# A change to a kernel

A Trainium2 kernel in Tile. Each change is traced through the code before it is run; then its result is given, and at the end why.

## The inputs

From the reference program:

~~~python
D_MODEL = 1024
BATCH = 1
SEQ = 1024
DEPTH = 1
DEC_BATCH = 8
DEC_SEQ = 1
PAST_LEN = 4096
PAGE_SIZE = 128
N_HEADS_A = 8
HEAD_DIM_A = 64
D_ATTN = N_HEADS_A * HEAD_DIM_A
DILATED_PATTERNS = ((128, 1), (512, 4), (2048, 16))
MAX_WINDOW = 2048
NUM_BUCKETS = 32
MAX_DISTANCE = 2048
N_HEADS_B = 16
HEAD_DIM_B = 64
D_INNER = N_HEADS_B * HEAD_DIM_B
N_SSM_GROUPS = 2
HEADS_PER_GROUP = N_HEADS_B // N_SSM_GROUPS
D_STATE = 128
CONV_WIDTH = 4
SSD_CHUNK = 128
D_XBC = D_INNER + 2 * N_SSM_GROUPS * D_STATE
D_MIX = D_ATTN + D_INNER
D_IN_PROJ = 3 * D_ATTN + D_INNER + D_XBC + N_HEADS_B
N_MEM = 256
N_HEADS_X = 4
HEAD_DIM_X = D_MODEL // N_HEADS_X
D_FF = ((8 * D_MODEL // 3 + 127) // 128) * 128
EPS = 1e-6
NEG_INF = -1e30
kernel_name = "hymba_dilated_ssd_macaron_step"
~~~

The reference program's inputs, by name, type and shape:

~~~text
x_prompt: float32 [1, 1024, 1024]
x_sample: float32 [8, 1, 1024]
cache_win_k: float32 [1, 8, 2048, 8, 64]
cache_win_v: float32 [1, 8, 2048, 8, 64]
cache_conv: float32 [1, 8, 3, 1536]
state_ssm: float32 [1, 8, 16, 64, 128]
cache_mem_k: float32 [1, 8, 256, 4, 256]
cache_mem_v: float32 [1, 8, 256, 4, 256]
mem_prompt: float32 [1, 256, 1024]
rel_bias: float32 [32, 8]
g_ffn1: float32 [1, 1024]
w1_gate: float32 [1, 1024, 2816]
w1_up: float32 [1, 1024, 2816]
w1_down: float32 [1, 2816, 1024]
g_mix: float32 [1, 1024]
w_in: float32 [1, 1024, 4112]
conv_w: float32 [1, 4, 1536]
conv_b: float32 [1, 1536]
dt_bias: float32 [1, 16]
a_log: float32 [1, 16]
d_skip: float32 [1, 16]
g_ssm: float32 [1, 1024]
w_out: float32 [1, 1536, 1024]
g_mem: float32 [1, 1024]
w_ck: float32 [1, 1024, 1024]
w_cv: float32 [1, 1024, 1024]
g_cross: float32 [1, 1024]
w_cq: float32 [1, 1024, 1024]
w_co: float32 [1, 1024, 1024]
g_ffn2: float32 [1, 1024]
w2_gate: float32 [1, 1024, 2816]
w2_up: float32 [1, 1024, 2816]
w2_down: float32 [1, 2816, 1024]
g_final: float32 [1024]
~~~

## The kernel

This version passes the check below. Parts that the changes do not touch are left out, as marked.

~~~python
import math
from contextlib import ExitStack, nullcontext
import numpy as np
import concourse.bass as bass
import concourse.tile as tile
from concourse import mybir
from concourse._compat import with_exitstack
F32 = mybir.dt.float32
F32R = mybir.dt.float32r
I32 = mybir.dt.int32
AF = mybir.ActivationFunctionType
OP = mybir.AluOpType
# ... lines 13 to 16 left out
T = SEQ + NDEC
DM = 1024
DFF = 2816
KD = DM // 128
EPS = 1e-6
NEG = -1e30
TGS = ((0, 344), (344, 344), (688, 344))
NTT = SEQ // 128
PA = 388
GR = ((0, PA), (PA, PA), (2 * PA, T - 2 * PA))
# ... lines 27 to 29 left out
FACTOR_ENG = "PPPPDDPPPPPPDP"
# ... lines 31 to 38 left out
def _shape_constants():
# ... lines 40 to 43 left out
    one = (np.arange(32)[:, None] == _bucket(d)[None]) & (c > 0)[None]
# ... lines 45 to 50 left out
    row = np.arange(128)
# ... lines 52 to 58 left out
def tile_step(ctx, tc, a, o):
# ... lines 60 to 67 left out
    st = {}
    def phase(es, side="left", **pools):
        for key, bufs in pools.items():
            st["n"] = st.get("n", 0) + 1
            st[key] = es.enter_context(tc.tile_pool(name=f"{key}{st['n']}", bufs=bufs, side=side, reuse_waits="tile"))
# ... lines 73 to 75 left out
        tag, bufs = (("x1", 4), ("x1", 4), ("x2", 2), ("x3", 2))[k // 2]
# ... lines 77 to 83 left out
    sq_, acc_, g1_, u1_ = ring("tu", 4, PA), ring("ts", 3, PA), ring("tg", 2, PA), ring("tv", 2, 344)
    ip = sq_(128).bitcast(I32)
    nc.gpsimd.iota(ip, pattern=[[1, 128]], base=0, channel_multiplier=-1)
    ident = cp.tile([128, 128], F32, name="ident")
    nc.vector.tensor_scalar(ident, ip, 0.0, None, op0=OP.is_equal)
    triu = cp.tile([128, 128], F32, name="triu")
    nc.vector.tensor_scalar(triu, ip, 0.0, None, op0=OP.is_ge)
    one_d = cp.tile([128, 1], F32, name="one_d")
    nc.vector.memset(one_d, 1.0 / DM)
    one_g = cp.tile([128, 1], F32, name="one_g")
    nc.vector.memset(one_g, 1.0 / 512)
# ... lines 95 to 97 left out
    def PT(name="pt"):
        return pp.tile([128, 4, 128], F32, name=name, tag="t", bufs=2)
    def PO(name="po"):
        return pp.tile([128, 512], F32, name=name, tag="o", bufs=1)
    pair = ExitStack()
    def banks(shape, bufs):
        pair.close()
        st["n"] = st.get("n", 0) + 1
        st["pair"] = pair.enter_context(tc.tile_pool(name=f"pair{st['n']}", bufs=bufs, space=PSUM, reuse_waits="tile"))
        st["shape"], st["bufs"] = shape, bufs
# ... lines 108 to 110 left out
    banks((128, 512), 2)
    flat = lambda p: p.rearrange("p a b -> p (a b)")
    cols = {name: i * 8 for i, name in enumerate(ROWS[:6])}
    cols["g_final"] = 108
    vin = sq_(128)[:116]
    nc.scalar.dma_start(vin, a["rows"])
    gv = cp.tile([128, 116], F32, name="gv")
    pv = PT("pv")
    nc.tensor.transpose(pv[:, 0, :116], vin, ident[:116, :116])
# ... lines 120 to 123 left out
    def rstd(out, ms):
        pn, n = out.shape
        v, y, w = (cp.tile([128, 12], F32, name=nm, tag=nm, bufs=4)[:pn, :n] for nm in ("rs_v", "rs_y", "rs_w"))
        nc.vector.tensor_scalar(v, ms, EPS, None, op0=OP.add)
        nc.vector.tensor_scalar(w.bitcast(I32), v.bitcast(I32), 1, None, op0=OP.logical_shift_right)
        nc.vector.tensor_scalar(y.bitcast(I32), w.bitcast(I32), -1.0, float(0x5f3759df), op0=OP.mult, op1=OP.add)
        for i in range(3):
# ... lines 131 to 137 stand in the diff
        pf = flat(PT("prow"))
        for j in range(parts):
            q = min(j * w, n - w)
# ... lines 141 to 150 stand in the diff
    def norm(g, **kw):
        return {"g": g, "xh": [A(f"xh{k}") for k in range(KD)], "xl": [A(f"xl{k}") for k in range(KD)], **kw}
    def nstat(N, x, k, ti, eng=nc.gpsimd):
        t0, n = N["groups"][ti]
        s = slice(t0, t0 + n)
        acc = N["acc"][ti]
        q = N["sq"](n) if k else acc
        nc.scalar.activation(q, x[k][:, s], AF.Square)
# ... lines 159 to 165 stand in the diff
        nc.vector.scalar_tensor_tensor(l, x[k][:, s], g, h.bitcast(F32), op0=OP.mult, op1=OP.subtract)
    def wt(name, dt):
        return wp.tile([128, 1024], dt, name=name, tag="w", bufs=4)
    def wload(src, dve=0, dst=None):
        raw = wp.tile([128, 1040], F32, name="wr", tag="wr", bufs=2)
# ... lines 171 to 175 left out
        hi, lo = dst or (wt(nm, F32R) for nm in ("wh", "wl"))
        nc.scalar.copy(hi[:, :w], raw[:, :w])
# ... lines 178 to 192 left out
    P0, P1, R = (slice(t0, t0 + n) for t0, n in GR)
    NR = GR[2][1]
    MATS = ("B11", "B21", "B22", "T2", "T3", "T1", "T4")
    def pair_of(q, name, n):
        return tuple(q.tile([128, n], F32R, name=name + i) for i in "hl")
    def put(dst, src, eng):
        nc.scalar.copy(dst[0], src)
        eng.tensor_sub(dst[1], src, dst[0].bitcast(F32))
    def factors(es, side, F, names):
        phase(es, side, fr=1)
        for nm in names:
            n, w = (KD, NR) if nm == "R" else (KD // 2, PA)
            F[nm] = [pair_of(st["fr"], f"{nm}{k}", w) for k in range(n)]
# ... lines 206 to 232 stand in the diff
            normed(b, x, g, r, k, R)
            put(F["R"][k], b, nc.gpsimd if k % 2 else nc.vector)
    SUMS = {"S1": ("A21", "A22", OP.add), "S2": ("S1", "A11", OP.subtract), "S3": ("A11", "A21", OP.subtract),
            "S4": ("A12", "S2", OP.subtract)}
    def two(n):
        t = wt("fw", F32R)
        return t[:, :n], t[:, n:2 * n]
    def split(hl, src, like=lambda t: t, eng=None):
        hi, lo = like(hl[0]), like(hl[1])
        if not eng:
            st["turn"] = not st.get("turn")
            eng = nc.vector if st["turn"] else nc.gpsimd
        nc.scalar.copy(hi, src)
        eng.tensor_sub(lo, src, hi.bitcast(F32))
# ... lines 247 to 249 left out
        st["load"] = nc.sync.dma_start(t if len(src.shape) == 2 else t.rearrange("p (k c) -> p k c", c=src.shape[2]), src).ins
        return t
    def three(ps, w, j, v, start, stop):
        js = slice(j * 128, (j + 1) * 128)
        for i, (l, m) in enumerate(((w[0], v[0]), (w[0], v[1]), (w[1], v[0]))):
# ... lines 255 to 261 stand in the diff
            if not m:
                return wt("fs", F32)
            if not held:
                held.append(rp.tile([128, T], F32, name="fs", tag="r"))
            return held[0]
        sets = [[PD("fb") for _ in range(3)] + [PO("fb")], [flat(PT("fb")) for _ in range(2)] + [PS("fb"), PS("fb")]]
        cut = lambda p: p[:, :2 * NR].rearrange("p (i t) -> p i t", t=NR)
        sets = [([p[:, :PA] for p in q[:3]], cut(q[3])) for q in sets]
        for bk, _ in sets:
            h = F["B11"][0][0]
            nc.tensor.matmul(bk[1], h[:, :128], h, start=True, stop=True, skip_group_check=True)
        def bank_set():
            st["set"] = not st.get("set")
            return sets[st["set"]]
# ... lines 276 to 280 left out
        def gate_up(m):
            q = m % 2
            t, e, out = {}, {}, []
            def mat(name):
                if not t:
                    g_, u_ = raw_(cols_of(wg, m * 128)), raw_(cols_of(wu, m * 128))
                    t.update(A11=g_[:, :512], A12=g_[:, 512:], A21=u_[:, :512], A22=u_[:, 512:], sums=sums_of(m))
                if name in SUMS:
                    sums = t["sums"]
                    for nm in {"S2": ("S1", "S2"), "S1": ()}.get(name, (name,)):
                        add_up(nm, t, sums[:, :512] if nm in ("S1", "S3") else sums[:, 512:1024])
                return split(two(512), t[name])
            def rest(name, w):
                i = name in ("A21", "A22")
                first, last = name in ("A11", "A21"), name in ("A12", "A22")
                for j in range(4):
                    three(e["rb"][:, int(i)], w, j, F["R"][j + (4 if name in ("A12", "A22") else 0)], first and j == 0, last and j == 3)
            def product(name, b, f, first, late):
                def mm(w):
                    if not e:
                        e["bk"], e["rb"] = bank_set()
                    if name in ("A21", "A22") and not late:
                        rest(name, w)
                    if f:
                        for j in range(4):
                            three(e["bk"][b], w, j, F[f][j], first and j == 0, j == 3)
                    if name in ("A11", "A12") and not late:
                        rest(name, w)
# ... lines 309 to 313 left out
            def rest_end2():
                put(Hd["R"][q], e["hr"], nc.vector)
            def seed():
                nc.scalar.copy(e["bk"][1], e["bk"][0])
            def kept(name, b):
                def ev():
                    e[name] = acc_(PA)
                    nc.scalar.copy(e[name], e["bk"][b])
                return ev
            def silu():
                e["g0"] = g1_(PA)
                nc.scalar.activation(e["g0"], e["bk"][0], AF.Silu)
            def up1():
                e["u1"] = sq_(PA)
                nc.vector.tensor_add(e["u1"], e["bk"][1], e["s1"])
            def gate1():
                e["g1"] = g1_(PA)
                nc.vector.tensor_add(e["g1"], e["bk"][2], e["U2"])
                nc.scalar.activation(e["g1"], e["g1"], AF.Silu)
            def hid1():
                u1 = e["u1"]
                nc.vector.scalar_tensor_tensor(u1, u1, 0.5, e["g1"], op0=OP.mult, op1=OP.mult)
                if Hd["plain"]:
                    put(Hd["B22" if q else "B12"], u1, nc.vector)
                elif q:
                    b12, t1 = Hd["b"]
                    nc.vector.tensor_sub(t1, u1, t1)
                    put(Hd["T2"], t1, nc.vector)
            def hid1b():
                if q and not Hd["plain"]:
                    b12, u1 = Hd["b"][0], e["u1"]
                    put(Hd["B22"], u1, nc.gpsimd)
                    nc.vector.tensor_sub(b12, u1, b12)
                    put(Hd["T3"], b12, nc.gpsimd)
            def hid0():
                u0 = e["u0"] = sq_(PA)
                nc.vector.scalar_tensor_tensor(u0, e["bk"][1], 0.5, e["g0"], op0=OP.mult, op1=OP.mult)
                put(Hd["B21" if q else "B11"], u0, nc.vector)
# ... lines 352 to 354 left out
            def hid0b():
                if not late:
# ... lines 357 to 360 left out
                elif q:
                    nc.vector.tensor_sub(u0, u0, Hd["b"][1])
                    put(Hd["T4"], u0, nc.gpsimd)
                else:
                    nc.vector.tensor_sub(u0, u1, u0)
                    put(Hd["T1"], u0, nc.gpsimd)
                    Hd["b"] = (u1, u0)
            late = m == 0
            for name, b, f, first, evs in (
                    ("A11", 0, "B11", True, (seed,)), ("A12", 0, "B21", False, (silu,)), ("S2", 1, "T2", False, (kept("U2", 1),)),
                    ("S1", 2, "T1", True, (kept("s1", 2),)), ("S3", 1, "T3", False, (up1,)), ("S4", 2, "B22", False, (gate1, hid1, hid1b)),
                    ("A21", None, None, False, ()), ("A22", 1, "T4", False, (hid0 if late else ends, hid0b))):
                if late and name == "A21":
                    continue
# ... lines 375 to 381 stand in the diff
            out, raws = [], []
            twice = lambda t: t.rearrange("p (i c) -> p i c", i=2)
            for c in range(2):
                t, U = {}, []
                def mats(names, c=c, t=t):
                    cs = slice(c * 256, (c + 1) * 256)
                    if not raws:
                        raws.extend(raw_(wd[m * 128:(m + 1) * 128]) for m in (m0, m0 + 1))
                    if not t:
                        wa, wb = (twice(r_)[:, :, cs] for r_ in raws)
                        t.update(A11=wa[:, 0], A21=wa[:, 1], A12=wb[:, 0], A22=wb[:, 1], wa=wa, wb=wb, sums=sums_of(1))
                    if names[0] in SUMS:
                        i = 0 if names[0] == "S1" else 2
                        for j, nm in enumerate(() if i else ("S1", "S2", "S3", "S4")):
                            add_up(nm, t, t["sums"][:, j * 256:(j + 1) * 256])
                        hl = split(two(512), t["sums"][:, i * 256:(i + 2) * 256], eng=nc.gpsimd)
                    else:
                        hl = split(two(512), t["wa" if names[0] == "A11" else "wb"], twice, eng=nc.gpsimd)
                    return [tuple(h[:, i * 256:(i + 1) * 256] for h in hl) for i in range(2)]
                def add(x_, b):
                    nc.vector.tensor_add(x_, x_, b)
                def moved(x_, b):
                    t_ = acc_(PA)
                    nc.scalar.copy(t_, b)
                    nc.gpsimd.tensor_add(x_, x_, t_)
                def first(W, c=c, U=U):
                    for u in range(2):
                        bk, r2 = bank_set()
                        U.append({"b": bk, "x": (x[2 * c + u], x[2 * c + u + 4]), "r": r2, "j": u})
                    for e in U:
                        three(e["b"][0], W[0], e["j"], Hd["B11"], True, True)
                        nc.scalar.copy(e["b"][1], e["b"][0])
# ... lines 414 to 416 left out
                def sums12(W, U=U):
                    for i, b, f, r_ in ((0, 2, "T1", 1), (1, 1, "T2", 0)):
                        for e in U:
                            three(e["b"][b], W[i], e["j"], Hd[f], i == 0, True)
                            add(e["x"][r_][:, P1], e["b"][b])
                def sums34(W, U=U):
                    for i, b, f, r_ in ((1, 2, "B22", 0), (0, 1, "T3", 1)):
                        for e in U:
                            three(e["b"][b], W[i], e["j"], Hd[f], False, True)
                            add(e["x"][r_][:, P1], e["b"][b])
                def final(W, U=U):
                    for i, b, f in ((0, 0, "B21"), (1, 1, "T4")):
                        for e in U:
                            three(e["b"][b], W[i], e["j"], Hd[f], False, True)
                            if i:
                                add(e["x"][1][:, P0], e["b"][1])
                            else:
                                moved(e["x"][0][:, P0], e["b"][0])
                        for e in U:
                            three(e["r"][:, i], W[i], e["j"], Hd["R"][1], False, True)
                            add(e["x"][i][:, R], e["r"][:, i])
                for names, mm in ((("A11", "A21"), first), (("S1", "S2"), sums12), (("S3", "S4"), sums34), (("A12", "A22"), final)):
                    out.append((lambda names=names, mats=mats: mats(names), mm, ()))
            return out
        AHEAD = 1
        def run(units):
            slots, W, left = [], {}, []
# ... lines 444 to 447 left out
            for i in range(-AHEAD, len(slots)):
# ... lines 449 to 456 left out
                todo, left = left, []
# ... lines 458 to 463 left out
            while left:
                todo, left = left, []
# ... lines 466 to 469 left out
        def down_last(m0):
            W = {}
# ... lines 472 to 519 left out
    ph, pr_, sv, sx = ExitStack(), ExitStack(), ExitStack(), ExitStack()
    phase(sv, su=1)
    su = st["tp"] = st["su"]
    F = factors(pr_, "right", {}, MATS[:3] + ("R",))
# ... lines 524 to 573 left out
    def mem_k(m):
        W = queue.pop(0)
# ... lines 576 to 587 left out
    def mem_v(i, ps):
        q4, h = i // 2, i % 2
        W = queue.pop(0)
# ... lines 591 to 609 left out
        tiles = [(t, xin[t].shape[0], xin[t]) for t in range(t0, t1)]
# ... lines 611 to 618 left out
    def prep(k):
        ts = [sq_(PA) for _ in range(4)] if k % 2 else [acc_(PA), acc_(PA), acc_(PA), g1_(PA)]
        b11, b12, b21, b22 = ts
        for b, i, s in ((b11, k, P0), (b12, k, P1), (b21, k + 4, P0), (b22, k + 4, P1)):
            normed(b, x, "g_ffn1", r, i, s)
        eng = lambda i: nc.vector if FACTOR_ENG[i + 7 * (k % 2)] == "D" else nc.gpsimd
# ... lines 625 to 646 left out
    def bias_in(i):
# ... lines 648 to 651 left out
        def rest():
            p = flat(PT("prb"))
            nc.tensor.matmul(p[:nr, :n], wm, hot, start=True, stop=True)
            rb = stage()[:nr, :n]
            nc.scalar.copy(rb, p[:nr, :n])
            nc.sync.dma_start(r_scr[:, c:c + n] if c < RP else bd_scr[:, c - RP:c - RP + n], rb)
# ... lines 658 to 660 left out
    for e in START:
# ... lines 662 to 666 left out
        elif e == "l":
# ... lines 668 to 670 left out
        elif e == "w":
            w_next(nw)
            nw += 1
        elif e == "h":
            bs.append(bias_in(nb))
            nb += 1
        elif e == "b":
            bs.pop(0)()
        elif e == "x":
            x_in(*groups.pop(0))
        elif e == "R":
            rows_in()
        elif e == "f":
            sx.close()
            factors(pr_, "right", F, MATS[3:])
        elif e == "k":
            mem_k(nk)
            nk += 1
        elif e == "v":
# ... lines 690 to 693 left out
        elif e in "0123":
            prep(int(e))
        elif e == "r":
            prep_r(F, x, "g_ffn1", r)
    taps_in()
    sv.close()
    phase(ph, fh=1)
    def mid1(m):
        if m == 3:
            with tc.issue_after(st["load"]):
                nc.sync.dma_start(o[10][0, :, 0:2], a["cache_conv"][0, :, 1:3])
        if m >= 4 and m % 2 == 0 and m < 20:
            h = m // 2 - 2
            with tc.issue_after(st["load"]):
                nc.sync.dma_start(u_scr[h], r_scr[h:h + 1].broadcast_to([128, RP]))
    mx0, lx = ExitStack(), ExitStack()
    M = {}
    def turn1():
        pr_.close()
        phase(mx0, "right", ap=1)
        phase(lx, lw=1)
        M.update(norm("g_mix", **stats(GR, sq_, g1_)))
    def fin1(b, ti):
        t0, n = GR[ti]
        nsplit(M, x, b, slice(t0, t0 + n))
        nstat(M, x, b, ti)
        if ti == 2:
            nc.sync.dma_start(x_scr[b * 128:(b + 1) * 128], x[b])
    ffn(x, F, a["w1_gate"][0], a["w1_up"][0], a["w1_down"][0], fin1, turn1, mid1)
    lx.close()
    ph.close()
    w_in = a["w_in"][0]
    mx = ExitStack()
    hx = ExitStack()
    phase(hx, hp=3)
    phase(mx, mp=1)
    mp = st["tp"] = st["mp"]
# ... lines 731 to 738 stand in the diff
            p = banks[ti] if banks else PD(name)
            dense(p[:, :n], [(blk(W, k), (N["xh"][k][:, s], N["xl"][k][:, s])) for k in range(KD)])
            evac(p[:, :n], s, n)
            if not ti:
                flush()
    r = M["r"]
    def qkv(hp):
        tag = "hb" if hp % 2 else "ha"
        q32, k32, v32 = (H(tag, nm)[:, :T] for nm in ("q32", "k32", "v32"))
        for i, (dst, sc) in enumerate(((q32, 0.125), (k32, 1.0), (v32, 1.0))):
            W = wload(cols_of(w_in, i * 512 + hp * 128))
# ... lines 750 to 752 left out
        pd8 = PT("pd8")
        for i, v in enumerate((q32, k32, v32)):
            nc.tensor.transpose(pd8[:8, i], v[:, SEQ:T], ident)
        for i, n in ((0, 2), (2, 1)):
            c8 = acc_()[:8, :n * 128]
            nc.vector.tensor_copy(c8, flat(pd8)[:8, i * 128:(i + n) * 128])
# ... lines 759 to 762 left out
    def conv_block(m):
        W = wload(cols_of(w_in, 2560 + m * 128))
# ... lines 765 to 768 left out
        def ev(p, s, n):
# ... lines 770 to 774 left out
            nc.scalar.copy(tail, raw[:, SEQ:SEQ + 11])
            cv = tq.tile([128, SEQ], F32, name="cv", tag="cv", bufs=1)
            nc.scalar.activation(cv, raw[:, 3:3 + SEQ], AF.Identity, scale=hw(3), bias=hv[:, gg, 0, mi:mi + 1])
            for i in range(3):
                nc.vector.scalar_tensor_tensor(cv, raw[:, i:i + SEQ], hw(i), cv, op0=OP.mult, op1=OP.add)
            th = raw[:, 3:3 + SEQ]
            nc.scalar.activation(th, cv, AF.Tanh)
            nc.vector.scalar_tensor_tensor(cv, th, 1.0, cv, op0=OP.add, op1=OP.mult)
            nc.sync.dma_start(xbc_scr[m * 128:(m + 1) * 128], cv)
            def rows():
                q = PD("pcv")
                nc.tensor.transpose(q[:11, :128], tail, ident)
                cvo = tq.tile([16, 128], F32, name="cvo", tag="cvo", bufs=1)[:11]
                nc.scalar.copy(cvo, q[:11, :128])
                nc.sync.dma_start(o[4][0, 0][:, m * 128:(m + 1) * 128], cvo[0:3])
                nc.sync.dma_start(o[10][0, :, 2, m * 128:(m + 1) * 128], cvo[3:11])
            late.append(rows)
        proj(M, W, ev, "pxbc")
    def z_block(m, tag=sq_):
        W = wload(cols_of(w_in, 1536 + m * 128))
        def ev(p, s, n):
# ... lines 796 to 798 left out
            nc.vector.scalar_tensor_tensor(th, th, 1.0, p, op0=OP.add, op1=OP.mult)
# ... lines 800 to 802 left out
    phase(pre, pq=1)
# ... lines 804 to 878 left out
    at = ExitStack()
    phase(at, tq=1)
    tq = st["tq"]
    SL = lambda name, bufs, dt=F32: tq.tile([128, 1024], dt, name=name, tag=name, bufs=bufs)
    def attention(hp, q32, k32, v32):
# ... lines 884 to 899 left out
        for e in range(2):
# ... lines 901 to 914 left out
            for b in range(NTT):
# ... lines 916 to 924 left out
                nm = tmp("nm", shape=(128, 1), bufs=4)
# ... lines 926 to 969 left out
    phase(sp_, sp=1)
# ... lines 971 to 1068 left out
    def ssd(g, c):
# ... lines 1070 to 1087 left out
        p = PT("pcb")
        nc.tensor.matmul(p[:, 0], B[:, ck], C[:, ck], start=True, stop=True)
        nc.tensor.transpose(p[:, 1], B[:, ck], ident)
# ... lines 1091 to 1093 left out
        nc.scalar.copy(btk, p[:, 1])
# ... lines 1095 to 1097 left out
        p = PT("pxt")
        for j in range(4):
            nc.tensor.transpose(p[:, j], xc[4 * g + j][:, ck], ident)
        pst = PS("pst")
        xd = []
        for u in range(2):
            h4 = slice(g * 8 + u * 4, g * 8 + u * 4 + 4)
            xdt = g1_(256)
            nc.vector.tensor_mul(v8(xdt, 64), v8(flat(p)[:, u * 256:(u + 1) * 256], 64), b64(dtk[:, c, h4], 4))
# ... lines 1107 to 1109 left out
            xd.append(xdt)
        py = PO("py")
# ... lines 1112 to 1119 left out
        for j in range(4):
            m = 4 * g + j
            nc.vector.scalar_tensor_tensor(xc[m][:, ck], xc[m][:, ck], dsk[:, m:m + 1], py[:, j * 128:(j + 1) * 128],
                                           op0=OP.mult, op1=OP.add)
# ... lines 1124 to 1127 left out
        else:
            nc.scalar.copy(hn, pst)
        hst[g] = hn
    def state_out(g):
        p = PT("phs")
        for j in range(4):
            nc.tensor.transpose(p[:, j], hst[g][:, j * 128:(j + 1) * 128], ident)
        sg = sp.tile([128, 1024], F32, name="hsg", tag="E", bufs=2)[:, :512].rearrange("p (j n) -> p j n", n=128)
        nc.scalar.copy(sg, p)
        st["late"] = nc.sync.dma_start(o[5][0, 0, g * 8:g * 8 + 8].rearrange("(j e) p n -> (e p) j n", e=2), sg).ins
    def gate(g, ti):
# ... lines 1139 to 1141 left out
        for u in range(2):
            zt = (sp.tile([128, 1024], F32, name="zt", tag="E", bufs=2) if g and ti == 2 else H("ha", "zt"))[:, :2 * n].rearrange("p (j t) -> p j t", t=n)
            m = 4 * g + 2 * u
            nc.sync.dma_start(zt, z_scr[m * 128:(m + 2) * 128, s].rearrange("(j p) t -> p j t", p=128))
            for j in range(2):
                e = nc.vector if g and j else nc.gpsimd
                e.tensor_mul(xc[m + j][:, s], xc[m + j][:, s], zt[:, j])
                nc.scalar.activation(zt[:, j], xc[m + j][:, s], AF.Square)
            zs.append(zt)
# ... lines 1151 to 1157 stand in the diff
        for m in range(4 * g, 4 * g + 4):
            nc.scalar.activation(yh[m][:, s], xc[m][:, s], AF.Copy, scale=gain("g_ssm", m))
            nc.vector.scalar_tensor_tensor(yl[m][:, s], xc[m][:, s], gain("g_ssm", m), yh[m][:, s].bitcast(F32),
                                           op0=OP.mult, op1=OP.subtract)
    cct = mp.tile([128, 6, NDEC, 3], F32, name="cct")
# ... lines 1163 to 1165 left out
    def dec_conv(g):
# ... lines 1167 to 1170 left out
        pf = flat(PT("pcc"))
        for m in range(6):
            nc.tensor.transpose(pf[:, m * 24:(m + 1) * 24], cc_[:, m * 128:(m + 1) * 128], ident[:24, :24])
        nc.vector.tensor_copy(cct.rearrange("p m b i -> p (m b i)"), pf[:, :144])
        wb = lambda i: hv[:, g, i, :, None].to_broadcast([128, 6, NDEC])
# ... lines 1176 to 1182 left out
        nc.vector.scalar_tensor_tensor(xd, ct, 1.0, xd, op0=OP.add, op1=OP.mult)
        nc.vector.tensor_mul(dtx[g], xd[:, 0:4], ddb[:, 0, g * 4:g * 4 + 4])
        p = PT("pbc")
        for j in range(2):
            nc.tensor.transpose(p[:8, j], xd[:, 4 + j], ident)
        bcT = sq_()[:8, :256]
        nc.vector.tensor_copy(bcT, flat(p)[:8, :256])
        nc.sync.dma_start(bc_scr[g], bcT)
    def dec_ssm(g, b0):
        sv = H("hb", "sv")[:, :1024].rearrange("p (b j n) -> p b j n", b=2, n=128)
        hs = slice(g * 8, g * 8 + 8)
        for u in range(2):
            b = b0 + u
            nc.sync.dma_start(sv[:, u], a["state_ssm"][0, b, hs].rearrange("(j e) p n -> (e p) j n", e=2))
            bb = acc_()[:, :256]
# ... lines 1198 to 1203 left out
            nc.vector.tensor_mul(t1, sv[:, u], bb[:, None, 128:].to_broadcast([128, 4, 128]))
            nc.vector.tensor_reduce(yd[g][:, :, b], t1, mybir.AxisListType.X, OP.add)
            nc.sync.dma_start(o[11][0, b, hs].rearrange("(j e) p n -> (e p) j n", e=2), sv[:, u])
    def dec_out(g):
        nc.vector.tensor_mul(dtx[g], xcd[:, g, 0:4], dsk[:, g * 4:g * 4 + 4, None].to_broadcast([128, 4, NDEC]))
# ... lines 1209 to 1213 left out
    def w_out2(part, mp):
        W = wload(w_out[part * 512:(part + 1) * 512].rearrange("(k p) n -> p k n", p=128)[:, :, mp * 256:(mp + 1) * 256])
        return [[tuple(t[:, k * 256 + i * 128:k * 256 + i * 128 + 128] for t in W) for k in range(4)] for i in range(2)]
    def wout_o(mp):
        for i, W in enumerate(w_out2(0, mp)):
            rows = slice((2 * mp + i) * 128, (2 * mp + i + 1) * 128)
            for t0, n in TGS:
                s = slice(t0, t0 + n)
                t_ = sq_()
# ... lines 1223 to 1227 left out
    def wout_a(mp):
        for i, W in enumerate(w_out2(1, mp)):
# ... lines 1230 to 1232 left out
            for t0, n in TGS:
# ... lines 1234 to 1236 left out
                t_ = sq_()
                nc.vector.tensor_mul(t_, p[:, :n], rg[0][:, s])
                nc.gpsimd.tensor_add(x[m][:, s], x[m][:, s], t_)
    yh, yl, rg = [None] * 8, [None] * 8, [None] * 2
# ... lines 1241 to 1259 left out
    rg[0] = sp.tile([128, T], F32, name="rg0", tag="bc4", bufs=4)
    big = lambda nm: sp.tile([128, T], F32R, name=nm, tag="bc4", bufs=4)
    rg[1] = big("rg1").bitcast(F32)
    gates = {0: (0, 0), 1: (0, 1), 2: (0, 2), 5: (1, 0), 7: (1, 1)}
    for c in range(NTT):
        ssd(1, c)
        flush()
# ... lines 1267 to 1272 left out
        if c == 1:
            oh, ol = [], []
            for k in range(4):
# ... lines 1276 to 1278 left out
                nc.scalar.copy(h_, ot)
                nc.vector.tensor_sub(l_, ot, h_.bitcast(F32))
                oh.append(h_)
                ol.append(l_)
        if c > 1 and c % 2:
            wout_o(c // 2 - 1)
        if c == 3:
            for m in range(4):
                yh[m], yl[m] = A(f"yh{m}"), A(f"yl{m}")
# ... lines 1288 to 1293 stand in the diff
    wout_o(3)
    for mp_ in range(2):
        wout_a(mp_)
    for m in range(4, 8):
        yh[m], yl[m] = (H(tag, nm, F32R)[:, :T] if m < 7 else big(nm) for nm, tag in (("yh", "ha"), ("yl", "hb")))
# ... lines 1299 to 1304 stand in the diff
        wout_a(mp_)
    N = norm("g_cross", **stats(TGS, acc_, sq_))
    for m in range(KD):
        W = wload(w_out[1024:].rearrange("(k p) n -> p k n", p=128)[:, :, m * 128:(m + 1) * 128])
        for ti, (t0, n) in enumerate(TGS):
# ... lines 1310 to 1312 left out
            t_ = sq_()
            nc.vector.tensor_mul(t_, p[:, :n], rg[1][:, s])
            nc.vector.tensor_add(x[m][:, s], x[m][:, s], t_)
            nstat(N, x, m, ti)
        nc.sync.dma_start(x2_scr[m * 128:(m + 1) * 128], x[m])
    for ti in range(3):
        for m in range(KD):
            nsplit(N, x, m, slice(TGS[ti][0], sum(TGS[ti])))
    sp_.close()
    mx.close()
    w_cq, w_co = a["w_cq"][0], a["w_co"][0]
    r = N["r"]
    cc = ExitStack()
    phase(cc, cq=1)
    cq = st["tp"] = st["cq"]
    banks((128, 512), 1)
    acts = [None] * KD
# ... lines 1330 to 1333 left out
    nc.vector.tensor_reduce(fold, ident.rearrange("p (g j) -> p j g", j=32)[:, :8], mybir.AxisListType.X, OP.add)
    def cross_q(h):
        q32[h] = [H(tag, "q32")[:, :T] for tag in ("ha", "hb")]
        cqd = cq.tile([8, 256], F32, name="cqd", tag="cqd", bufs=2)
        for d in range(2):
            W = wload(cols_of(w_cq, h * 256 + d * 128))
# ... lines 1340 to 1342 left out
            proj(N, W, ev, "pcq", [PS("pcq"), st["pair"].tile([128, 512], F32, name="pcq", tag="q", bufs=1), PO("pcq")] if h + 1 == d else None)
            def rows(d=d, q=q):
                p8 = PD("pq8")
                nc.tensor.transpose(p8[:8, :128], q[:, SEQ:T], ident)
# ... lines 1347 to 1349 left out
            late.append(rows)
        if h == 3:
            flush()
    def cross_dec(h):
# ... lines 1354 to 1358 left out
        for b0 in (0, 4):
            qb = cq.tile([128, 4, 256], F32, name="cqb", tag="cqb", bufs=1)
            nc.sync.dma_start(qb, bass.AP(tensor=cq_scr.tensor, offset=cq_scr[h, b0].offset, ap=[[0, 128], [1, 1024]]))
            for mt in range(2):
                kt = cached(a["cache_mem_k"], b0, mt)
                for b in range(4):
                    nc.vector.tensor_tensor_reduce(kt[:, b], kt[:, b], qb[:, b], 1.0, 0.0, OP.mult, OP.add,
# ... lines 1366 to 1371 left out
        pf = flat(p)[:8, :256]
        nc.vector.tensor_reduce(nm8[:, 0:1], pf, mybir.AxisListType.X, OP.max)
        nc.vector.tensor_scalar(nm8[:, 0:1], nm8[:, 0:1], -1.0, None, op0=OP.mult)
        nc.scalar.activation(S8, pf, AF.Exp, bias=nm8[:, 0:1], accum_out=nm8[:, 1:2])
# ... lines 1376 to 1404 left out
    def cross_att(h):
# ... lines 1406 to 1417 left out
        for hf in range(2):
            qh, ql = (cq.tile([128, 2, 512], F32R, name=nm, tag="qs", bufs=2) for nm in ("qh", "ql"))
            cs = slice(hf * 512, (hf + 1) * 512)
            for d in range(2):
                nc.scalar.copy(qh[:, d], q32[h][d][:, cs])
                nc.vector.tensor_sub(ql[:, d], q32[h][d][:, cs], qh[:, d].bitcast(F32))
            pr = X(4, "cpr")[:, :1024].rearrange("p (j m) -> p j m", m=256)
            for tt in range(2):
# ... lines 1426 to 1433 left out
                nm = tmp("cnm", shape=(128, 2), bufs=4)
                nc.vector.tensor_reduce(nm, ps, mybir.AxisListType.X, OP.max)
                nc.vector.tensor_scalar(nm, nm, -1.0, None, op0=OP.mult)
                sm = tmp("csm", shape=(128, 2), bufs=4)
                for u in range(2):
                    nc.scalar.activation(pr[:, tt * 2 + u], ps[:, u], AF.Exp, bias=nm[:, u:u + 1], accum_out=sm[:, u:u + 1])
# ... lines 1440 to 1444 left out
            for mt in range(2):
                p = PT("pct")
                for j in range(4):
                    nc.tensor.transpose(p[:, j], pr[:, j, mt * 128:(mt + 1) * 128], ident)
                nc.scalar.copy(th[:, mt], flat(p))
                nc.vector.tensor_sub(tl[:, mt], flat(p), th[:, mt].bitcast(F32))
            for d in range(2):
# ... lines 1452 to 1458 left out
                if h < 2:
                    og = cq.tile([128, 512], F32, name="cog", tag="cog", bufs=2)
                    nc.scalar.copy(og, po)
                    row = h * 256 + d * 128
                    nc.sync.dma_start(co_scr[row:row + 128, cs], og)
                else:
                    h_, l_ = (t[:, cs] for t in acts[2 * h + d])
                    nc.scalar.copy(h_, po)
                    nc.vector.tensor_sub(l_, po, h_.bitcast(F32))
    def cross_in(k):
# ... lines 1469 to 1471 left out
        nc.scalar.copy(h_, ot)
# ... lines 1473 to 1480 left out
    cross_q(3)
    for k in range(4):
        cross_in(k)
    acts[4:] = [(A("coh"), A("col")) for _ in range(4)]
    cross_dec(2)
# ... lines 1486 to 1501 stand in the diff
        for t0, n in TGS:
            s = slice(t0, t0 + n)
# ... lines 1504 to 1509 stand in the diff
        for m in range(KD):
            if not ti:
                t = A("cw")
                W[m] = wload(wco(1, m), dst=(t[:, :512], t[:, 512:1024]))
# ... lines 1514 to 1527 stand in the diff
        pl.close()
        pr_.close()
        phase(yx, "right", lw=1)
        st["tp"] = st["lw"]
        st["sqs"] = st["lw"].tile([128, T], F32, name="fsq")
    def fin2(b, ti):
        t0, n = GR[ti]
        s = slice(t0, t0 + n)
        acc = st["sqs"][:, s]
        q = st["lw"].tile([128, PA], F32, name="fq", tag="fq", bufs=3)[:, :n] if b else acc
        nc.scalar.activation(q, x[b][:, s], AF.Square)
        if b:
            (nc.vector if ti == 2 else nc.gpsimd).tensor_add(acc, acc, q)
        nc.scalar.activation(x[b][:, s], x[b][:, s], AF.Copy, scale=gain("g_final", b))
        if b == KD - 1:
# ... lines 1543 to 1549 left out
    def final_rstd(ti):
        pf = PO("pfs")
        for j, (t, tk) in enumerate(blocks(ti)):
            nc.tensor.matmul(pf[:tk.stop - tk.start, j:j + 1], st["sqs"][:, tk], one_d, start=True, stop=True)
        f = tmp("fr", shape=(128, 4), bufs=3)
        full = 3 if ti < 2 else 2
        rstd(f[:, :full], pf[:, :full])
        if full < 3:
            rstd(f[:NDEC, 2:3], pf[:NDEC, 2:3])
        return f
    def emit(ti):
        for j, (t, tk) in enumerate(blocks(ti)):
# ... lines 1562 to 1565 left out
            elif j % 2:
                ps = [flat(PT("pfn")) for _ in range(2)]
            else:
                ps = [PS("pf") for _ in range(2)]
            for k in range(KD):
                nc.tensor.transpose(ps[k // 4][:w, k % 4 * 128:k % 4 * 128 + 128], x[k][:, tk], ident)
# ... lines 1572 to 1578 stand in the diff
        'mem_prompt', 'rel_bias', 'g_ffn1', 'w1_gate', 'w1_up', 'w1_down', 'g_mix', 'w_in', 'conv_w', 'conv_b',
        'dt_bias', 'a_log', 'd_skip', 'g_ssm', 'w_out', 'g_mem', 'w_ck', 'w_cv', 'g_cross', 'w_cq', 'w_co', 'g_ffn2',
        'w2_gate', 'w2_up', 'w2_down', 'g_final']
_OUTS = [((1, 1024, 1024), 'float32'), ((8, 1, 1024), 'float32'), ((1, 1, 1024, 8, 64), 'float32'),
         ((1, 1, 1024, 8, 64), 'float32'), ((1, 1, 3, 1536), 'float32'), ((1, 1, 16, 64, 128), 'float32'),
         ((1, 1, 256, 4, 256), 'float32'), ((1, 1, 256, 4, 256), 'float32'), ((1, 8, 1, 8, 64), 'float32'),
         ((1, 8, 1, 8, 64), 'float32'), ((1, 8, 3, 1536), 'float32'), ((1, 8, 16, 64, 128), 'float32')]
def kernel(**inputs):
# ... lines 1587 to 1591 left out
    given["rows"] = np.concatenate([np.asarray(given.pop(name)).reshape(-1, 128) for name in ROWS])
# ... lines 1593 to 1598 left out
    for i, (shape, dtype) in enumerate(_OUTS):
        outs.append(nc.dram_tensor(f"out_{i}_dram", shape, mybir.dt.from_np(np.dtype(dtype)), kind="ExternalOutput").ap())
# ... lines 1601 to 1604 left out
~~~

## The check

Each version is built for the chip and then run in the instruction-level simulator with its race detector on. The run must end, and the outputs must be finite and agree with the reference within bounds. A version can fail by a data race, a semaphore race, a deadlock, NaN or inf, wrong values, a read of memory that it has not written, or a refusal by the build. The simulator fills memory that was never written with NaN and refuses most reads of bytes that still belong to an earlier tile. Tile gives a tile its slot at its first write; tiles of one tag take their slots in the order in which the code first writes them, while other ready work may be reordered; a deadlock over slots is found when the kernel is built.

## Change 1, to the kernel above

~~~diff
--- before.py
+++ after.py
@@ -131,7 +131,7 @@
             nc.vector.scalar_tensor_tensor(w, y, -0.5, y, op0=OP.mult, op1=OP.mult)
             nc.vector.tensor_mul(w, w, v)
             nc.vector.scalar_tensor_tensor(out if i == 2 else y, w, 1.5, y, op0=OP.add, op1=OP.mult)
-    def rstd_row(acc, one):
+    def rstd_start(acc, one):
         n = acc.shape[1]
         parts = -(-n // 128)
         w = -(-n // parts)
@@ -141,10 +141,15 @@
             nc.tensor.matmul(pf[:w, 500 + j:501 + j], acc[:, q:q + w], one, start=True, stop=True)
         c = cp.tile([128, 4], F32, name="rs_c", tag="rs_c", bufs=4)
         rstd(c[:w, :parts], pf[:w, 500:500 + parts])
-        for j in range(parts):
-            q = min(j * w, n - w)
-            nc.tensor.transpose(pf[:, q:q + w], c[:w, j:j + 1].to_broadcast([w, 128]), ident[:w, :w])
-        return pf[:, :n]
+        def finish():
+            pf = flat(PT("prow"))
+            for j in range(parts):
+                q = min(j * w, n - w)
+                nc.tensor.transpose(pf[:, q:q + w], c[:w, j:j + 1].to_broadcast([w, 128]), ident[:w, :w])
+            return pf[:, :n]
+        return finish
+    def rstd_row(acc, one):
+        return rstd_start(acc, one)()
     def stats(groups, acc, sq):
         return {"groups": groups, "acc": [acc(n) for _, n in groups], "sq": sq,
                 "r": rp.tile([128, T], F32, name="r", tag="r")}
@@ -159,7 +164,10 @@
         if k:
             N["add", ti] = (nc.vector if k == KD - 1 else eng).tensor_add(acc, acc, q).ins
         if k == KD - 1:
-            nc.scalar.copy(N["r"][:, s], rstd_row(acc, one_d))
+            row = rstd_start(acc, one_d)
+            N["row", ti] = lambda: nc.scalar.copy(N["r"][:, s], row())
+            if not N.get("later"):
+                N["row", ti]()
     def nsplit(N, x, k, s):
         g, h, l = gain(N["g"], k), N["xh"][k][:, s], N["xl"][k][:, s]
         nc.scalar.activation(h, x[k][:, s], AF.Copy, scale=g)
@@ -206,27 +214,6 @@
         return F
     def normed(out, x, g, r, k, s):
         nc.vector.scalar_tensor_tensor(out, x[k][:, s], gain(g, k), r[:, s], op0=OP.mult, op1=OP.mult)
-    def prep_p0(F, x, g, r):
-        F["b"] = []
-        for k in range(KD):
-            b = hid("pb")
-            normed(b, x, g, r, k, P0)
-            put(F["B11" if k < 4 else "B21"][k % 4], b, nc.gpsimd if k % 2 else nc.vector)
-            F["b"].append(b)
-    def prep_p1(F, x, g, r):
-        for k in range(KD // 2):
-            b11, b21, b12, b22 = F["b"][k], F["b"][k + 4], hid("pb"), hid("pb")
-            normed(b12, x, g, r, k, P1)
-            nc.gpsimd.tensor_sub(b11, b12, b11)
-            normed(b22, x, g, r, k + 4, P1)
-            put(F["B22"][k], b22, nc.gpsimd)
-            nc.vector.tensor_sub(b12, b22, b12)
-            nc.vector.tensor_sub(b22, b22, b11)
-            put(F["T1"][k], b11, nc.gpsimd)
-            put(F["T2"][k], b22, nc.vector)
-            nc.vector.tensor_sub(b21, b21, b22)
-            put(F["T3"][k], b12, nc.vector)
-            put(F["T4"][k], b21, nc.gpsimd)
     def prep_r(F, x, g, r):
         for k in range(KD):
             b = u1_(NR)
@@ -255,7 +242,7 @@
             nc.tensor.matmul(ps, l[:, js], m, start=bool(start and not i), stop=bool(stop and i == 2), skip_group_check=True)
     def hid(name, dt=F32):
         return st["fh"].tile([128, PA], dt, name=name, tag="hP", bufs=14)
-    def ffn(x, F, wg, wu, wd, fin, turn, mid=None):
+    def ffn(x, F, wg, wu, wd, fin, turn, mid=None, rest_in=None):
         Hd = {}
         held = []
         def sums_of(m):
@@ -375,7 +362,11 @@
                 out.append((lambda name=name: mat(name), product(name, b, f, first, late), evs))
             if late:
                 for name in ("A11", "A12", "A21", "A22"):
-                    out.append((lambda name=name: mat(name), lambda w, name=name: rest(name, w),
+                    def only(w, name=name):
+                        if name == "A11" and rest_in:
+                            rest_in()
+                        rest(name, w)
+                    out.append((lambda name=name: mat(name), only,
                                 (rest_end, rest_end2) if name == "A22" else ()))
             return out
         def down(m0):
@@ -731,8 +722,9 @@
     pre = ExitStack()
     late = []
     def flush():
-        while late:
-            late.pop()()
+        todo, late[:] = late[:], []
+        while todo:
+            todo.pop()()
     def proj(N, W, evac, name="pj", banks=None):
         for ti, (t0, n) in enumerate(TGS):
             s = slice(t0, t0 + n)
@@ -1151,7 +1143,10 @@
         nc.gpsimd.tensor_add(zs[0], zs[0], zs[1])
         acc = zs[0][:, 0]
         nc.gpsimd.tensor_add(acc, acc, zs[0][:, 1])
-        late.append(lambda: nc.scalar.copy(rg[g][:, s], rstd_row(acc, one_g)))
+        def begin():
+            row = rstd_start(acc, one_g)
+            late.append(lambda: nc.scalar.copy(rg[g][:, s], row()))
+        late.append(begin)
     def gate_split(g, ti):
         t0, n = TGS[ti]
         s = slice(t0, t0 + n)
@@ -1288,6 +1283,7 @@
             for ti in range(3):
                 gate_split(0, ti)
     flush()
+    flush()
     dec_out(1)
     state_out(1)
     x = [None] * KD
@@ -1299,6 +1295,7 @@
     for ti in range(3):
         if ti == 2:
             gate(1, ti)
+            flush()
             flush()
         gate_split(1, ti)
     for mp_ in range(2, 4):
@@ -1486,16 +1483,9 @@
     cross_att(2)
     cross_dec(3)
     cross_att(3)
-    banks((128, 512), 2)
-    cc.close()
-    hx.close()
-    ph, pl, pr_ = ExitStack(), ExitStack(), ExitStack()
-    phase(ph, fh=1)
-    F = factors(pl, "left", {}, MATS[:3])
+    wco = lambda half, m: w_co[half * 512:half * 512 + 512].rearrange("(k p) n -> p k n", p=128)[:, :, m * 128:(m + 1) * 128]
     x = [None] * KD
-    N = stats(GR, acc_, sq_)
-    wco = lambda half, m: w_co[half * 512:half * 512 + 512].rearrange("(k p) n -> p k n", p=128)[:, :, m * 128:(m + 1) * 128]
-    for m in range(KD):
+    def wco_a(m):
         x[m] = X(m, f"x{m}")
         nc.sync.dma_start(x[m], x2_scr[m * 128:(m + 1) * 128])
         W = wload(wco(0, m))
@@ -1504,6 +1494,34 @@
             p = PD("pco")
             dense(p[:, :n], [(blk(W, k), (acts[k][0][:, s], acts[k][1][:, s])) for k in range(4)])
             nc.vector.tensor_add(x[m][:, s], x[m][:, s], p[:, :n])
+    for m in range(4):
+        wco_a(m)
+    banks((128, 512), 2)
+    cc.close()
+    hx.close()
+    ph, pl, pr_ = ExitStack(), ExitStack(), ExitStack()
+    phase(ph, fh=1)
+    F = factors(pl, "left", {}, MATS[:3])
+    N = stats(GR, acc_, sq_)
+    for m in range(4, KD):
+        wco_a(m)
+    N["later"] = True
+    F["v"] = {}
+    def prep_p0(k):
+        b = F["v"]["B21" if k >= 4 else "T1", k % 4] = hid("pb")
+        normed(b, x, "g_ffn2", N["r"], k, P0)
+        put(F["B11" if k < 4 else "B21"][k % 4], b, nc.gpsimd if k % 2 else nc.vector)
+    def prep_p1(k):
+        v = F["v"]
+        b11, b21, b12, b22 = v["T1", k], v["B21", k], *((hid("pb"), hid("pb")) if k < 3 else (g1_(PA), g1_(PA)))
+        normed(b12, x, "g_ffn2", N["r"], k, P1)
+        normed(b22, x, "g_ffn2", N["r"], k + 4, P1)
+        nc.vector.tensor_sub(b11, b12, b11)
+        put(F["B22"][k], b22, nc.gpsimd)
+        nc.vector.tensor_sub(b12, b22, b12)
+        nc.vector.tensor_sub(b22, b22, b11)
+        nc.gpsimd.tensor_sub(b21, b21, b22)
+        v["T2", k], v["T3", k], v["T4", k] = b22, b12, b21
     W = {}
     for ti, (t0, n) in enumerate(GR):
         s = slice(t0, t0 + n)
@@ -1514,14 +1532,26 @@
             p = PD("pco")
             dense(p[:, :n], [(blk(W[m], k), (acts[4 + k][0][:, s], acts[4 + k][1][:, s])) for k in range(4)])
             nc.vector.tensor_add(x[m][:, s], x[m][:, s], p[:, :n])
-            nstat(N, x, m, ti, nc.vector if ti else nc.gpsimd)
+            nstat(N, x, m, ti)
+            if ti and not m:
+                N["row", ti - 1]()
+            if ti == 1 and m:
+                prep_p0(m - 1)
+            if ti == 2 and m:
+                if m == 1:
+                    prep_p0(KD - 1)
+                elif m % 2:
+                    prep_p1(m // 2 - 1)
+    prep_p1(3)
     mx0.close()
     r = N["r"]
     factors(pr_, "right", F, ("R",) + MATS[3:])
-    with tc.issue_after(N["add", 1]):
-        prep_p0(F, x, "g_ffn2", r)
-    prep_p1(F, x, "g_ffn2", r)
-    prep_r(F, x, "g_ffn2", r)
+    for nm, eng in (("T2", nc.vector), ("T1", nc.gpsimd), ("T3", nc.vector), ("T4", nc.gpsimd)):
+        for k in range(KD // 2):
+            put(F[nm][k], F["v"][nm, k], eng)
+    def rest2():
+        N["row", 2]()
+        prep_r(F, x, "g_ffn2", r)
     yx = ExitStack()
     fr = {}
     def turn2():
@@ -1572,7 +1602,7 @@
             nc.vector.tensor_scalar(yt[:w, :512], ps[0][:w], fr[ti][:w, j:j + 1], None, op0=OP.mult)
             nc.scalar.activation(yt[:w, 512:], ps[1][:w], AF.Copy, scale=fr[ti][:w, j:j + 1])
             nc.sync.dma_start(o[0][0, tk] if t < NTT else o[1][:, 0], yt[:w])
-    ffn(x, F, a["w2_gate"][0], a["w2_up"][0], a["w2_down"][0], fin2, turn2)
+    ffn(x, F, a["w2_gate"][0], a["w2_up"][0], a["w2_down"][0], fin2, turn2, rest_in=rest2)
     yx.close()
     ph.close()
 _INS = ['x_prompt', 'x_sample', 'cache_win_k', 'cache_win_v', 'cache_conv', 'state_ssm', 'cache_mem_k', 'cache_mem_v',
~~~

### Trace

1. Hunks in order.
- `rstd_row` splits into `rstd_start` (matmuls into a PT tile, `rs_c`, `rstd`) and `finish` (a second PT tile, transposes).
- `nstat` stores the row copy as `N["row", ti]` and runs it at once unless `N["later"]` is set.
- The old `prep_p0`/`prep_p1` go.
- `ffn` gains `rest_in`, called in the first rest unit of gate_up(0).
- `flush` takes a snapshot of `late`; `gate` uses two flush stages; two extra `flush()` calls appear.
- `wco_a(0..3)` moves ahead of `banks`, `cc.close()` and `hx.close()`.
- New `prep_p0(k)`/`prep_p1(k)` run inside the GR loop, the T puts come after `factors`, and `rest2` is handed to the second ffn.

2. Names and closures. `row` and `s` are locals of each `nstat` call, so each lambda holds its own. `norm` dictionaries have no "later" key, and `.get` gives None, so fin1 and cross still copy at once. `rs_c` has 4 buffers and at most one or two are held. `rstd` copies with `rs_v/y/w` are unaffected. Legal.

3. `flush`. `todo, late[:] = late[:], []` copies before clearing, so items appended while running wait for the next flush. Trips: gate(0,0) at c=0; the c=1 flush runs `begin`, the c=2 flush runs the copy. gate(0,2) at c=2 finishes at c=4. gate(1,0) at c=5 finishes at c=7. gate(1,1) at c=7 needs the two flushes after the loop. gate(1,2) has two. `rg[0]` is complete before `wout_a`, and `rg[1]` before the g_cross loop. `begin` reads `acc` through its matmuls and `finish` reads only `c`, so the zt slots are not held longer. Nothing found here.

4. `wco_a(0..3)` early. The X slots for k 0..3 are tag "x1" with 4 buffers; `pr = X(4, "cpr")` is "x2". `acts[0..3]` come from `cross_in`, called before, and the dense reads only k 0..3. PD was already used for "pq8". The x2_scr rows were stored before cross. PD's body is left out. The sums are those of the old loop.

5. prep indices. At ti=1, m=0 row 0 is copied to `N["r"]`; m=1..7 gives `prep_p0(0..6)`, reading x P0, final since ti=0. At ti=2, m=0 copies row 1; m=1 gives `prep_p0(7)`; m=3, 5, 7 give `prep_p1(0,1,2)`; `prep_p1(3)` follows the loop. Keys: k=0..3 store ("T1",k), k=4..7 store ("B21",k-4), which is what prep_p1 reads. `N["r"]` P1 was written before it is read.

6. Arithmetic. T1 = b12-b11, B22 = b22, T3 = b22-b12, T2 = b22-T1, T4 = b21-T2, equal to the removed code. `put(F["B22"][k], b22, ...)` is ordered before b22 is overwritten by Tile's dependency tracking.

7. Slots of "hP": 8 from p0, 2 each for k=0,1,2, total 14 of 14. k=3 takes both `g1_` slots (ring of 2). No other g1_ or hid call is printed between there and the T puts, which read and release them. `acc_`: three accumulators in a ring of 3, last read by `rstd_start`; `kept` wants the ring only later. The tag "r" of rp is shared with `held`'s "fs"; `sums_of(0)` avoids it with `wt("fs")`, and m=1 first writes "fs" at its S2 sums, after gate_up(0)'s rest units. That closes.

8. `rest2` in the second ffn. `N["row", 2]()` calls `row()`, whose first act is `pf = flat(PT("prow"))`. PT is `tag="t", bufs=2`. Who holds that tag in ffn? `sets = [[PD...]+[PO], [flat(PT("fb")) for _ in range(2)] + [PS, PS]]`. Set 1 owns both PT tiles, and they serve the gate_up and down units of the ffn. The slot is given at first write, so which of them is written before rest2?

9. The first write of set 1's second PT is the opening loop: `nc.tensor.matmul(bk[1], ...)` for both sets. One slot is gone. The other PT is set 1's `bk[0]`. If gate_up(0) takes set 1, its "A11" product writes `e["bk"][0]` before any rest unit, so both slots are held when prow is written. If gate_up(0) takes set 0 (PD and PO), the other PT is still unwritten at rest2, prow gets that slot, is copied and released, and nothing blocks. The parity decides.

10. Parity of `st["set"]`. It begins unset, so the first call gives True, set 1. Calls in the first ffn: gate_up calls `bank_set()` once per 128 columns, DFF/128 = 2816/128 = 22. Each `down` calls it 2 (c) × 2 (u) = 4 times, an even number whatever the count of downs. `down_last` is left out, as are the five lines after `bank_set`. So printed calls are even; with an even number in down_last, which covers eight output blocks, `st["set"]` is False at the second ffn and its first call again yields set 1.

11. Follow set 1. The prow transposes need a "t" slot. Both fb tiles are released only after their last accessors, which are products of later m and the down passes. Can those run first? `only` issues `rest_in()` before `rest("A11", w)`, whose matmuls read `F["R"]`, written by `prep_r` from `r` columns R, which need prow. The rest weights sit in tag "w" with 4 buffers and are released only by those rest matmuls; weights for later m are first written after them. Later fb accessors therefore wait for weight slots, these for the rest matmuls, these for prow, and prow for fb. Reordering other ready work does not break that cycle.

12. Does an earlier PT clash as in step 8 exist in the old order? Before, `nstat` at ti=2 finished the row before ffn opened its sets, so the tag was free. The change is what moves a PT allocation between the opening matmul and the last use of fb.

13. Weighing. Values, indices, hP count and the flush stages agree. The one serious place is PT("prow") inside rest2, against two PT slots pinned by the second bank set. It is certain if gate_up(0) of the second ffn draws set 1, which the printed even counts favour; the unprinted down_last could flip it. The forecast is a slot deadlock found at the build; if parity falls the other way, the version passes, with that same PT write as its riskiest access.

Verdict before the run: it deadlocks (chance of passing: 36 in 100).

### Result

The version deadlocked.

~~~text
DeadlockException: Deadlock detected!
Tile prow_20209 (needed by I-20210, InstMatmult from kernel.py::148) is waiting for a slot of tag 't' of pool 'psum' (bufs=2); all of that tag's slots are held by fb_20048, fb_20049.
Tile fw_20295 (needed by I-20296, InstTensorCopy from kernel.py::232) is waiting for a slot of tag 'w' of pool 'weights' (bufs=4); all of that tag's slots are held by fw_20186, fw_20206, fw_20260, fw_20275.
Tile fraw_20465 (needed by I-20466, InstDMACopy from kernel.py::237) is waiting for a slot of tag 'wr' of pool 'weights' (bufs=2); all of that tag's slots are held by fraw_20290, fraw_20292.
Tile fs_20294 (needed by I-20344, InstTensorTensor from kernel.py::266) is waiting for a slot of tag 'r' of pool 'rows' (bufs=1); all of that tag's slots are held by r_19172.
If the tiles on a line above must be live at the same time, raise bufs= for their tag or give some of them another tag.
  line 1631, in kernel: with tile.TileContext(nc, schedule_with_timeline_sim=True) as tc:
~~~

## Trying a fix

Steps 8 to 11 found this. `prow_20209`, the `PT("prow")` of `N["row", 2]()`, waits for tag 't' (bufs=2), held by `fb_20048` and `fb_20049`. The 'w', 'wr' and 'r' lines queue behind it. Row 2 must finish before `ffn` takes both slots; only `prep_r` can stay late.

~~~diff
--- before.py
+++ after.py
@@ -1550,6 +1550,6 @@
         for k in range(KD // 2):
             put(F[nm][k], F["v"][nm, k], eng)
+    N["row", 2]()
     def rest2():
-        N["row", 2]()
         prep_r(F, x, "g_ffn2", r)
     yx = ExitStack()
~~~

Both `prow` tiles of row 2 are now first written before the `fb` tiles, and the scalar copy into `N["r"]` releases the last, so both 't' slots reach the bank set. `rest2` then takes no PSUM; its `prep_r` reads a finished `r`, which frees tag 'r' for `fs_20294`. The remaining risk is a second fault hidden by the first, likely in `u1_` slots or the late writes of `F["R"]`; that looks small. Chance of passing: 84 in 100.

The patched version passed the check.

The run confirms the cure: row 2's transposes and copy precede the bank sets, while `prep_r` stays in `rest_in`; the patched version was not run on a chip. It gives up the overlap of `finish` with gate_up(0)'s products. "Row 2 must finish before `ffn` takes both slots" is too strong: `finish` could also write a bank of the set that gate_up(0) did not draw.

## Why change 1 failed

The rule follows from the check's slot statement and the message: a tag has `bufs` slots, a tile takes one at its first write, and a slot stays taken while its tile still has accesses to come. A wait for a slot is a deadlock when no holder can give its slot up, because the later accesses of every holder depend, directly or through other slot waits, on the waiting tile. In the passing kernel `nstat` copied the row itself, before `ffn` opened its sets, so row 2 needed no `PT` while they were live.

On a chip. The build stops while the instructions are being ordered, so no program exists and nothing reaches a chip.

The trace in hindsight. The forecast was right, by the real cause. Steps 8, 9 and 11 decided it and hold: the deferred `PT` write, the two pinned slots, and the ring through the weights.

Step 10 guessed an even count for the unprinted `down_last`; both slots being held at the deferred write bears out that gate_up(0) drew set 1. Step 9's other parity was not run. Step 3 rests on unprinted lines for where `gate` stands relative to `flush()`. Step 7's order for `fs` and `r` agrees with the run of the patched version, which passed with no further change there.

To carry over. When a helper that allocates a tile is deferred into a phase holding long-lived tiles of the same tag, count that tag's slots at the new call, and follow whether the holders' later uses depend on the helper's result, directly or through waits for other slots.
